# A change to a kernel

A Trainium2 kernel in raw Bass. Each change is traced through the code before it is run; then its result is given, and at the end why.

## The inputs

From the reference program:

~~~python
D_MODEL = 1024
BATCH = 1
SEQ = 256
DEPTH = 1
PLE_DIM = 256
D_POOL = 512
POOL_WINDOWS = (2, 4, 8, 16)
N_POOL_GROUPS = len(POOL_WINDOWS)
POOL_GROUP = D_POOL // N_POOL_GROUPS
D_ATTN = D_MODEL - D_POOL
N_HEADS = 8
HEAD_DIM = D_ATTN // N_HEADS
MOBA_BLOCK = 256
MOBA_TOPK = 3
Q_CHUNK = 32
NUM_BUCKETS = 32
MAX_DISTANCE = 128
D_FF = 2816
CONV_WIDTH = 3
EPS = 1e-6
D_IN = D_POOL + 3 * D_ATTN
DEPTH_2 = 2
N_MEM = 256
N_MIXERS = 3
HEAD_DIM_2 = 64
MIX_HEADS = 12
MIX_WIDTH = MIX_HEADS * HEAD_DIM_2
XA_HEADS = 4
XA_WIDTH = XA_HEADS * HEAD_DIM_2
OUT_IN = MIX_WIDTH + XA_WIDTH
ROPE_THETA = 500000.0
ROT_DIM = HEAD_DIM_2 // 4
LN_EPS = 1e-5
RMS_EPS = 1e-6
DEEPNORM_ALPHA = (2.0 * DEPTH_2) ** 0.25
DEEPNORM_BETA = (8.0 * DEPTH_2) ** -0.25
NSA_KV_HEADS = 4
NSA_GROUP = MIX_HEADS // NSA_KV_HEADS
NSA_KV_WIDTH = NSA_KV_HEADS * HEAD_DIM_2
CMP_LEN = 32
CMP_STRIDE = 16
CMP_HIDDEN = 128
SEL_BLOCK = 64
SEL_TOPK = 16
WINDOW = 512
NSA_QBLOCK = 32
MLA_Q_RANK = 256
def setup_inputs(seed=0):
    out = dict(first_inputs(seed))
    for name, value in second_inputs(seed + 1).items():
        if name != "x":
            out[name + "_2"] = value
    return out
def setup_inputs(seed=0):
    import zlib
    import numpy as np
    out = dict(_drawn_inputs(seed))
    spreads = {}
    factors = {'conv_b': 3.584,
     'nsa_cmp_pe_2': 6.227,
     'mla_q_norm_2': 8.0,
     'mla_kv_norm_2': 8.0,
     'moe_b_grp_2': 6.314,
     'moe_b_exp_2': 8.0}
    for name, (base, spread) in spreads.items():
        noise = np.random.default_rng([zlib.crc32(name.encode()), seed]).standard_normal(out[name].shape)
        drawn = base * np.exp(spread * noise) if base else spread * noise
        out[name] = __import__('jax').numpy.asarray(drawn.astype(out[name].dtype))
    for name, factor in factors.items():
        out[name] = (out[name] * factor).astype(out[name].dtype)
    return out
~~~

## The kernel

This version passes the check below. Parts that the changes do not touch are left out, as marked.

~~~python
from contextlib import ExitStack
import numpy as np
import concourse.bass as bass
from concourse import mybir
F32 = mybir.dt.float32
F32R = mybir.dt.float32r
I32 = mybir.dt.int32
ALU = mybir.AluOpType
ACT = mybir.ActivationFunctionType
AX = mybir.AxisListType
T, D = 256, 1024
KC = 8
BIG = 1.0e30
DFF = 2816
NJ = DFF // 128
ALPHA = 4.0 ** 0.25
CAP = 64
NCMP = 15
TWO_PI_INV = float(np.float32(1.0 / (2.0 * np.pi)))
MAGIC = float(1.5 * 2.0 ** 23)
def two_pi_parts():
    parts, rest = [], 2.0 * np.pi
    for _ in range(4):
        m, e = np.frexp(rest)
        p = np.ldexp(np.floor(m * 512.0) / 512.0, e)
        parts.append(float(p))
        rest -= p
    return parts
# ... lines 29 to 39 left out
    onehot = np.zeros((33, 384), np.float32)
    ok = dist >= 0
    onehot[bucket[ok], j[ok]] = -1.0
# ... lines 43 to 54 left out
    row = np.concatenate([inv, cnt.reshape(-1), rank])
    row = np.broadcast_to(row, (128, row.size))
# ... lines 57 to 61 left out
C_ID, C_MASK, C_COK, C_INV, C_CNT, C_RANK, C_FLIP, C_UP, C_ONE, C_IOTA = 0, 128, 384, 414, 438, 502, 506, 634, 762, 890
C_TWO = C_IOTA + CAP
C_ALL = C_TWO + CAP
class Queue:
    def __init__(self, sem, serial=False):
        self.sem, self.count, self.ops, self.seen = sem, 0, [], {}
        self.serial = serial
    def wait(self, *toks):
        for tok in toks:
            if tok is None:
                continue
            if isinstance(tok, list):
                self.wait(*tok)
                continue
            sem, n = tok
            if self.seen.get(sem.name, 0) < n:
                self.seen[sem.name] = n
                self.ops.append(("wait", sem, n))
    def do(self, fn, *toks, inc=True):
        self.wait(*toks)
        if self.serial and self.count:
            self.wait((self.sem, self.count))
        if not inc:
            self.ops.append(("op", fn, None, 0))
            return None
        self.count += 1
        self.ops.append(("op", fn, self.sem, 1))
        return (self.sem, self.count)
    def dma(self, fn, sem, *toks):
        self.wait(*toks)
        self.ops.append(("op", fn, sem, 16))
# ... lines 93 to 111 left out
    def __init__(self, ap):
        self.ap, self.free = ap, []
        Place.made.append(self)
class Slot:
    def __init__(self, ap, sems):
        self.ap, self.halves = ap, [Place(ap[:, 0:2048]), Place(ap[:, 2048:4096])]
        for h, s in zip(self.halves, sems):
            h.sem, h.n = s, 0
    def give(self, toks):
        for h in self.halves:
            h.free = list(toks)
    free = property(None, give)
class Ring:
    def __init__(self, places):
        self.places, self.at = places, 0
    def take(self):
        p = self.places[self.at % len(self.places)]
        self.at += 1
        return p
def build(nc, ins, out, const, onehot, scratch):
    ctx = ExitStack()
    Place.made.clear()
    with ctx:
        def sb(name, shape, dt=F32):
            return ctx.enter_context(nc.sbuf_tensor(name, shape, dt))
        def sem(name):
            return ctx.enter_context(nc.semaphore(name))
        PE, V, S, G, SP = (Queue(sem(n)) for n in ("s_pe", "s_dve", "s_act", "s_pool", "s_sp"))
        G.serial = V.serial = S.serial = True
        banks = [Place(ctx.enter_context(nc.psum_tensor(f"ps{i}", [128, 512], F32))) for i in range(8)]
        work = Ring(banks[0:4])
        acc = banks[4:8]
        NSLOT = 5
        slots = []
        for i in range(NSLOT):
            if i == NSLOT - 2:
                with ExitStack() as same:
                    cuts = Ring([Place([same.enter_context(nc.sbuf_tensor(f"{n}{j}", [128, 1024], F32R))
# ... lines 150 to 152 left out
        ahead = []
        def fetch(units):
            got = [stream(*u, halves=h) for u, h in units]
            ahead.extend(got)
        def fork(count, tok, short, long):
# ... lines 158 to 194 left out
            return join
        def stream(*parts, halves=False):
            if ahead:
                return ahead.pop(0)
            sl = (mring if halves else wring).take()
            toks = []
            for h, (dst, src) in zip(sl.halves, parts):
                SP.dma(lambda e, d=dst(sl.ap), s=src: e.dma_start(d, s), h.sem,
                       h.free if halves else [o.free for o in sl.halves])
                h.n += 16
                toks.append((h.sem, h.n))
            sl.free = []
            return sl, toks
        def cols(w, kc, n0, n):
            return (lambda a: a[:, 0:kc * n].rearrange("p (c n) -> p c n", c=kc),
                    w[:, n0:n0 + n].rearrange("(c p) n -> p c n", p=128))
        def wview(sl, kc, n):
            return sl.ap[:, 0:kc * n].rearrange("p (c n) -> p c n", c=kc)
        x = sb("x", [128, 2, D])
        with ExitStack() as same:
            hTr, yTr = (same.enter_context(nc.sbuf_tensor(n, [128, KC, T], F32R)) for n in ("hTr", "yTr"))
# ... lines 216 to 219 left out
        colv = sb("colv", [128, 112])
# ... lines 221 to 223 left out
        with ExitStack() as same:
            xgr = [same.enter_context(nc.sbuf_tensor(f"xgr{i}", [128, 2048], F32R)) for i in range(2)]
            whr = [same.enter_context(nc.sbuf_tensor(f"whr{i}", [128, 2, 512], F32R)) for i in range(4)]
            wlr = [same.enter_context(nc.sbuf_tensor(f"wlr{i}", [128, 2, 512], F32R)) for i in range(4)]
        with ExitStack() as same:
            h2h, h2l = (same.enter_context(nc.sbuf_tensor(n, [128, NJ, T], F32R)) for n in ("h2h", "h2l"))
# ... lines 230 to 235 left out
        mv = sb("mv", [128, 2, 2, T])
        wge = sb("wge", [128, 2, KC, 20])
        bge = sb("bge", [128, 2, 20])
        w2c = sb("w2c", [128, 2, 64])
# ... lines 240 to 243 left out
        def sm(n):
            a = small[:, sm_at[0]:sm_at[0] + n]
            sm_at[0] += n
            return a
        ar_at = [0]
        def ar(n):
            a = arena[:, ar_at[0]:ar_at[0] + n]
            ar_at[0] += n
            assert ar_at[0] <= 12360
            return a
        G_MIX, G_FFN, PSC, QN, KN, CW, CB = 0, 8, 16, 20, 22, 23, 89
        s_x, s_cst, s_mem, s_small = sem("s_x"), sem("s_cst"), sem("s_mem"), sem("s_small")
        s_early, s_bias, s_out = sem("s_early"), sem("s_bias"), sem("s_out")
        ar_at[0] = 0
        mem = ar(2 * D).rearrange("p (t d) -> p t d", t=2)
        memT = ar(KC * T).rearrange("p (c t) -> p c t", c=KC)
        qk1 = ar(8 * T).rearrange("p (g t) -> p g t", g=8)
        rows = ar(128)
        relx = ar(8)
        oh = ar(384)
        rb = ar(384)
        pes = ar(128)
        btab = ar(8 * 256).rearrange("p (h s) -> p h s", h=8)
        posi = sm(3).bitcast(I32)
        SP.dma(lambda e: e.dma_start(cst[:, :], const), s_cst)
        SP.dma(lambda e: e.dma_start(mem, ins["mem_2"][0].rearrange("(t p) d -> p t d", p=128)), s_mem)
        SP.dma(lambda e: e.dma_start(x[:, :, :], ins["x"][0].rearrange("(t p) d -> p t d", p=128)), s_x)
        early = 0
        at = 0
        for name, view in (("g_mix_pre", 8), ("g_ffn_pre", 8), ("pool_scale", 4), ("mla_q_norm_2", 2),
                           ("mla_kv_norm_2", 1), ("conv_w", 66), ("conv_b", 22)):
            src = ins[name]
            if name == "conv_w":
                src = src[0].rearrange("k (j p) -> (k j) p", p=128)
            else:
                src = src[0].rearrange("(j p) -> j p", p=128)
            S.dma(lambda e, a=at, v=view, s=src: e.dma_start(rows[a:a + v, :], s), s_early)
            at += view
            early += 16
        NROWS = at
        S.dma(lambda e: e.dma_start(relx[0:32, :], ins["rel_bias"]), s_early)
        S.dma(lambda e: e.dma_start(oh[0:33, :], onehot), s_early)
        for k in range(2):
            S.dma(lambda e, k=k: e.dma_start(pes[16 * k:16 * k + 16, :],
                                             ins["nsa_cmp_pe_2"][0, k].rearrange("(c q) d -> c (q d)", q=2)), s_early)
        early += 16 * 4
        pcol = ins["positions_2"].rearrange("a t -> t a")
        for t in range(2):
            S.dma(lambda e, t=t: e.dma_start(posi[:, t:t + 1], pcol[t * 128:t * 128 + 128, :]), s_early)
        S.dma(lambda e: e.dma_start(posi[0:NCMP, 2:3], pcol[31:256:16, :], allow_slow_non_contiguous=True), s_early)
        early += 16 * 3
        T_early = (s_early, early)
        T_cst, T_x, T_mem = (s_cst, 16), (s_x, 16), (s_mem, 16)
        ns = 0
        for i in range(2):
            S.dma(lambda e, i=i: e.dma_start(wge[:, i, :, 0:4],
                                             ins["moe_w_grp_2"][i].rearrange("(c p) n -> p c n", p=128)), s_small)
            S.dma(lambda e, i=i: e.dma_start(wge[:, i, :, 4:20],
                                             ins["moe_w_exp_2"][i].rearrange("(c p) n -> p c n", p=128)), s_small)
            S.dma(lambda e, i=i: e.dma_start(bge[:, i, 0:4], ins["moe_b_grp_2"][i].partition_broadcast(128)), s_small)
            S.dma(lambda e, i=i: e.dma_start(bge[:, i, 4:20], ins["moe_b_exp_2"][i].partition_broadcast(128)), s_small)
            S.dma(lambda e, i=i: e.dma_start(w2c[:, i, :], ins["nsa_cmp_w2_2"][0, i]), s_small)
            ns += 80
        wpool = ar(4 * 128).rearrange("p (g d) -> p g d", g=4)
        S.dma(lambda e: e.dma_start(wpool, ins["w_pool"][0].rearrange("g c d -> c g d")), s_small)
        ns += 16
        T_small = (s_small, ns)
        def gain(i, row):
            g = gains[i]
            G.dma(lambda e, a=g.ap, r=row: e.dma_start(a[:, :], r.partition_broadcast(128)), g.sem, g.free)
            g.n += 16
            g.free = []
            return g, (g.sem, g.n)
        gp, g0 = gain(0, ins["g_mix_pre"][0]), gain(1, ins["g_mix_post"][0])
        half_pow = sm(8)
        k_pow = G.do(lambda e: e.memset(half_pow, -0.5))
        def rsqrt(dst, src, eps, scale, tok):
            a = V.do(lambda e: e.tensor_scalar(dst, src, scale, eps, ALU.mult, ALU.add), tok)
            n = src.shape[-1]
            return G.do(lambda e: e.tensor_tensor(dst, dst, half_pow[:, 0:n], ALU.pow), a, k_pow)
        sq = sm(8)
        rstd = sm(4)
        mean = sm(4)
        flip = [0]
        def evac(dst, src, tok, scale=None, eng=None):
            if eng is None:
                flip[0] ^= 1
                eng = "S" if flip[0] else "V"
            if eng == "S":
                if scale is None:
                    return S.do(lambda e: e.copy(dst, src), tok)
                return S.do(lambda e: e.mul(dst, src, scale), tok)
            if scale is None:
                return V.do(lambda e: e.tensor_copy(dst, src), tok)
            return V.do(lambda e: e.tensor_scalar(dst, src, scale, None, ALU.mult), tok)
        def evac2(dst, src, tok, scale=None):
            hi, lo = dst
            if scale is None:
                a = S.do(lambda e: e.copy(hi, src), tok)
                return V.do(lambda e: e.tensor_tensor(lo, src, hi.bitcast(F32), ALU.subtract), a)
            a = S.do(lambda e: e.mul(hi, src, scale), tok)
            return V.do(lambda e: e.scalar_tensor_tensor(lo, src, scale, hi.bitcast(F32), ALU.mult, ALU.subtract), a)
        plan, cutq = [], []
        def split():
            if not plan:
                return
            u = plan[0]
            if u["at"] == 0:
                u["sl"], u["wt"] = stream(*u["parts"])
            j, m, sl, pc = u["at"], u["m"], u["sl"], cuts.take()
            hi, lo = (a[:, 0:m] for a in pc.ap)
            src = sl.ap[:, j * m:j * m + m]
            a = S.do(lambda e: e.copy(hi, src), u["wt"], pc.free)
            k = V.do(lambda e: e.tensor_tensor(lo, src, hi.bitcast(F32), ALU.subtract), a, u["wt"])
            u["at"] += 1
# ... lines 359 to 362 left out
        def start(units):
            plan.extend(dict(parts=p, m=m, n=n, at=0) for p, m, n in units)
            for _ in range(4):
                split()
        def by_cols(w, n0, n):
            return [cols(w, KC, n0, n)], 2 * n, KC // 2
        def three(out, l, r, first, last, group=False, inc=False):
            for i, (a, b) in enumerate(((0, 0), (0, 1), (1, 0))):
                d = PE.do(lambda e, a=a, b=b, i=i: e.matmul(out, l[a], r[b], start=first and i == 0, stop=last and i == 2,
                                                            skip_group_check=group), inc=inc and i == 2)
            return d
        def tok3(pair, ltok, n, use):
# ... lines 375 to 389 left out
            return d
        def feat3(pair, ltok, n, chunk, use):
            bks = [work.take() for _ in range(2)]
            PE.wait(ltok, *[b.free for b in bks])
            for j in range(KC // 2):
                pc, k = cutq.pop(0)
                PE.wait(k)
                ds = []
                for c in range(2):
                    for h in range(2):
                        for q in range(2):
                            o = q * n + chunk(c, h)
                            d = three(bks[c].ap[:, h * 256:h * 256 + 256], [a[:, o:o + 128] for a in pc.ap],
                                      [a[:, 2 * j + q, :] for a in pair], j == 0 and q == 0 and h == 0,
                                      j == 3 and q == 1 and h == 1, True, inc=h == 1 and q == 1)
                    ds.append(d)
                pc.free = [d]
                split()
            for c in range(2):
                bks[c].free = [use(c, bks[c].ap, ds[c])]
            return d
        def pairs(c, h):
            return (2 * c + h) * 128
        def turn_row(t, src, dst, tok, eng=None):
            res = []
            for c in range(2):
                bk = work.take()
                PE.wait(tok, bk.free, T_cst)
                for q in range(4):
                    d = PE.do(lambda e, b=bk.ap, q=q, kc=4 * c + q: e.transpose(
# ... lines 420 to 428 left out
            return res
        def turn(src, dst, toks):
            return turn_row(0, src, dst, toks[0]) + turn_row(1, src, dst, toks[1])
        def rms_row(t, src, tok, g, gtok):
            a = S.do(lambda e: e.activation(z[:, t, :], src[:, t, :], ACT.Square, accum_out=sq[:, t:t + 1]), tok)
            r = rsqrt(rstd[:, t:t + 1], sq[:, t:t + 1], 1e-6, 1.0 / D, a)
            k = V.do(lambda e: e.scalar_tensor_tensor(
                z[:, t, :], src[:, t, :], rstd[:, t:t + 1], g.ap[:, :], ALU.mult, ALU.mult), r, gtok)
            g.free = [k]
            return k
        def lin_tok(lT, ltok, kcs, w, n0, n, use):
            sl, wt = stream(cols(w, kcs, n0, n))
            wv = wview(sl, kcs, n)
            for t in range(2):
                bk = work.take()
                PE.wait(ltok, bk.free, wt)
                for k in range(kcs):
                    d = PE.do(lambda e, b=bk.ap, k=k, t=t: e.matmul(
                        b[:, 0:n], lT[:, k, t * 128:t * 128 + 128], wv[:, k, :],
                        start=(k == 0), stop=(k == kcs - 1)), inc=(k == kcs - 1))
                bk.free = [use(t, bk.ap, d)]
            sl.free = [d]
            return d
        def lin_feat(lT, ltok, kcs, w, n0, n, use):
            sl, wt = stream(cols(w, kcs, n0, n))
            wv = wview(sl, kcs, n)
            for c in range(n // 256):
                bk = work.take()
                PE.wait(ltok, bk.free, wt)
                for q in range(2):
                    for k in range(kcs):
                        d = PE.do(lambda e, b=bk.ap, k=k, q=q, c=c: e.matmul(
                            b[:, q * 256:q * 256 + 256], wv[:, k, (2 * c + q) * 128:(2 * c + q) * 128 + 128],
                            lT[:, k, :], start=(k == 0), stop=(k == kcs - 1)), inc=(q == 1 and k == kcs - 1))
                bk.free = [use(c, bk.ap, d)]
            sl.free = [d]
            return d
        def refill():
            while plan and len(cutq) < 4:
                split()
        def out_proj(pair, ltok, use, row):
            tok3(pair, ltok, 512, lambda t, b, tok: use(t, 0, b, tok))
            bks = [work.take() for _ in range(2)]
# ... lines 472 to 484 left out
        def rms_add_row(t, g, gtok, tok):
            a = V.do(lambda e: e.tensor_reduce(sq[:, 4 + t:5 + t], ss4[:, t, :], AX.X, ALU.add), tok)
            r = rsqrt(rstd[:, 2 + t:3 + t], sq[:, 4 + t:5 + t], 1e-6, 1.0 / D, a)
            k = V.do(lambda e: e.scalar_tensor_tensor(
                z[:, t, :], z[:, t, :], rstd[:, 2 + t:3 + t], g.ap[:, :], ALU.mult, ALU.mult), r, gtok)
            g.free = [k]
            return V.do(lambda e: e.tensor_tensor(x[:, t, :], x[:, t, :], z[:, t, :], ALU.add), k)
        ss4 = sm(4).rearrange("p (t h) -> p t h", t=2)
        def keep_sq(t, hf, b, tok):
            a = V.do(lambda e: e.tensor_copy(z[:, t, hf * 512:hf * 512 + 512], b[:, :]), tok)
            jk = Lb.take()
            k = S.do(lambda e: e.activation(jk.ap[:, :], z[:, t, hf * 512:hf * 512 + 512], ACT.Square,
                                            accum_out=ss4[:, t, hf:hf + 1]), a, jk.free)
            jk.free = [k]
            return k
        st = sm(24).rearrange("p (t h s) -> p t h s", t=2, h=2)
        mvv = sm(4).rearrange("p (t s) -> p t s", t=2)
        def add_stats(t, hf, b, tok):
            a = V.do(lambda e: e.scalar_tensor_tensor(
                z[:, t, hf * 512:hf * 512 + 512], x[:, t, hf * 512:hf * 512 + 512], ALPHA, b[:, :],
                ALU.mult, ALU.add), tok)
            V.do(lambda e: e.bn_stats(st[:, t, hf, :], z[:, t, hf * 512:hf * 512 + 512]), a)
            return a
        ln = {}
        def ln_load(i, jn):
            ln[i, jn] = gain(0, ins["ln_g_2"][i, jn]), gain(1, ins["ln_b_2"][i, jn])
        def ln_row(t, i, jn):
            (gg, gt), (gb, bt) = ln[i, jn]
            a = V.do(lambda e: e.bn_aggr(mvv[:, t, :], st[:, t, :, :].rearrange("p h s -> p (h s)")))
            r = rsqrt(rstd[:, t:t + 1], mvv[:, t, 1:2], 1e-5, 1.0, a)
            k = V.do(lambda e: e.tensor_scalar(z[:, t, :], z[:, t, :], mvv[:, t, 0:1], rstd[:, t:t + 1],
                                               ALU.subtract, ALU.mult), r)
            k = V.do(lambda e: e.tensor_tensor(z[:, t, :], z[:, t, :], gg.ap[:, :], ALU.mult), k, gt)
            q = V if t else G
            k2 = q.do(lambda e: e.tensor_tensor(x[:, t, :], z[:, t, :], gb.ap[:, :], ALU.add), k, bt)
            gg.free, gb.free = [k], [*gb.free, k2]
            return k2
        sbank, tbank, obank = Ring(banks[0:3]), Ring(banks[3:6]), Ring(banks[6:8])
        mrs = Ring([Place(sm(6)) for _ in range(4)])
        def attention(jobs, ready, pair_out):
            n = len(jobs)
            for i in range(n + 3):
# ... lines 527 to 582 left out
                if i >= 3:
# ... lines 584 to 588 left out
                    hp, t = j["half"] * 64, j["t"]
                    mm = [(j["v"][q][s], j["T"].ap[:, o * 128:o * 128 + 128]) for o, (q, s) in enumerate(j["todo"])]
                    mm += j.get("extra", [])
                    for o, (l, r) in enumerate(mm):
                        d = PE.do(lambda e, o=o, l=l, r=r, b=ob.ap, hp=hp, t=t, n=len(mm): e.matmul(
                            b[hp:hp + 64, t * 128:t * 128 + 128], l, r, start=(o == 0), stop=(o == n - 1)),
# ... lines 595 to 598 left out
        def pair_jobs(heads, make):
            jobs = []
            for h in range(heads):
                for t in range(2):
                    j = make(h, t)
                    j.update(t=t, half=h % 2, pair=h // 2, first=(h % 2 == 0 and t == 0), last=(h % 2 == 1 and t == 1))
                    jobs.append(j)
            return jobs
        def msk(t):
            return (mask[:, 128:256], 128) if t == 0 else (mask[:, 0:256], 256)
        T_memT = turn(mem, memT, [T_mem, T_mem])
        T_mk = []
        def mem_kv(i):
            w = ins["mem_w_kv_2"][i]
            def keep_k(c, b, tok, i=i):
                k = evac(mkT[:, i, :, :], b[:, :].rearrange("p (c t) -> p c t", c=2), tok)
                T_mk.append(k)
                return k
            def keep_v(t, b, tok, i=i):
                k = evac(mv[:, i, t, :], b[:, 0:256], tok)
                T_mk.append(k)
                return k
            lin_feat(memT, T_memT, KC, w, 0, 256, keep_k)
            T_mem_done = lin_tok(memT, T_memT, KC, w, 256, 256, keep_v)
        mem_kv(0)
        bk = work.take()
        PE.wait(T_early, T_cst)
        d1 = PE.do(lambda e, b=bk.ap: e.transpose(b[:, 0:NROWS], rows[0:NROWS, :], ident[0:NROWS, 0:NROWS]))
        T_col = V.do(lambda e, b=bk.ap: e.tensor_copy(colv[:, 0:NROWS], b[:, 0:NROWS]), d1)
        bk.free = [T_col]
        ang = sm(72).rearrange("p (k n) -> p k n", k=3)
        trig = sm(144).rearrange("p (q k n) -> p q k n", q=2, k=3)
        kk_ = sm(72).rearrange("p (k n) -> p k n", k=3)
        posf = sm(3)
        inv = cst[:, C_INV:C_INV + 24]
        a0 = V.do(lambda e: e.memset(posf, 0.0))
        V.do(lambda e: e.tensor_copy(posf[:, 0:2], posi[:, 0:2]), T_early, a0)
        a0 = V.do(lambda e: e.tensor_copy(posf[0:NCMP, 2:3], posi[0:NCMP, 2:3]))
        for k in range(3):
            a1 = V.do(lambda e, k=k: e.tensor_scalar(ang[:, k, :], inv, posf[:, k:k + 1], None, ALU.mult), a0, T_cst)
        for q, shift in ((0, 0.25), (1, 0.0)):
            b1 = V.do(lambda e, s=shift: e.tensor_scalar(kk_, ang, TWO_PI_INV, s, ALU.mult, ALU.add), a1)
            b1 = V.do(lambda e: e.tensor_scalar(kk_, kk_, MAGIC, None, ALU.add), b1)
            b1 = V.do(lambda e: e.tensor_scalar(kk_, kk_, MAGIC, None, ALU.subtract), b1)
            cur = ang
            for part in two_pi_parts():
                b1 = V.do(lambda e, q=q, c=cur, p=part: e.scalar_tensor_tensor(
                    trig[:, q, :, :], kk_, -p, c, ALU.mult, ALU.add), b1)
                cur = trig[:, q, :, :]
            if q == 0:
                b1 = V.do(lambda e: e.tensor_scalar(trig[:, 0, :, :], trig[:, 0, :, :], float(np.pi / 2), None,
                                                    ALU.add), b1)
            b1 = V.do(lambda e, q=q: e.tensor_scalar(trig[:, q, :, :], trig[:, q, :, :], 3.14159, -3.14159,
                                                     ALU.min, ALU.max), b1)
        T_trig = S.do(lambda e: e.activation(trig, trig, ACT.Sin), b1)
        def rope(x1, x2, k, lo, hi, heads, tmp, tok, p=128):
# ... lines 655 to 657 left out
                c, s = c.unsqueeze(1), s.unsqueeze(1)
            c, s = c.broadcast_to([p, *heads, n]), s.broadcast_to([p, *heads, n])
            V.wait(tok, T_trig)
            V.do(lambda e: e.tensor_tensor(tmp[0], x1, c, ALU.mult))
            V.do(lambda e: e.tensor_tensor(tmp[1], x2, s, ALU.mult))
            V.do(lambda e: e.tensor_tensor(tmp[2], x1, s, ALU.mult))
            a = V.do(lambda e: e.tensor_tensor(tmp[3], x2, c, ALU.mult))
            V.do(lambda e: e.tensor_tensor(x1, tmp[0], tmp[1], ALU.subtract), a)
            return V.do(lambda e: e.tensor_tensor(x2, tmp[2], tmp[3], ALU.add))
        a = G.do(lambda e: e.memset(relx[32:33, :], 1.0))
        bk = work.take()
        d = PE.do(lambda e, b=bk.ap: e.matmul(b[0:8, 0:384], relx[0:33, :], oh[0:33, :], start=True, stop=True),
                  T_early, a, bk.free)
        k = V.do(lambda e, b=bk.ap: e.tensor_copy(rb[0:8, :], b[0:8, 0:384]), d)
        bk.free = [k]
        S.dma(lambda e: e.dma_start(scratch, rb[0:8, :]), s_bias, k)
        for h in range(8):
            src = bass.AP(scratch.tensor, scratch.offset + h * 384, [[1, 128], [1, 256]])
            S.dma(lambda e, h=h, src=src: e.dma_start(qk1[:, h, :], src), s_bias, (s_bias, 16))
        T_hT = turn(z, (hTr, yTr), [rms_row(t, x, T_x, *gp) for t in range(2)])
        gf = gain(0, ins["g_ffn_pre"][0])
        w_in, w_up, w_down, w_n = ins["w_in"][0], ins["w_up"][0], ins["w_down"][0], ins["nsa_w_in_2"][0]
        start([by_cols(w_in, n0, 512) for n0 in (0, 512, 1024, 1536)]
              + [by_cols(ins["w_out"][0], n0, 512) for n0 in (0, 512)]
              + [([(lambda a, gv=gv: a[:, 0:4096].rearrange("p (c n) -> p c n", c=8)[:, :, gv * 256:gv * 256 + 256],
                    w_up[:, gv * DFF + u * 256:gv * DFF + u * 256 + 256].rearrange("(c p) n -> p c n", p=128))
                   for gv in range(2)], 1024, 4) for u in range(NJ // 2)]
              + [([(lambda a, n=n: a[:, 0:n * 1024].rearrange("p (c n) -> p c n", c=n),
                    w_down[u * 512:u * 512 + n * 128, :].rearrange("(c p) n -> p c n", p=128))], 1024, n)
                 for u, n in ((u, min(4, NJ - 4 * u)) for u in range(6))]
              + [by_cols(ins["w_ple_gate"][0], n0, 512) for n0 in (0, 512)]
              + [by_cols(w_n, c * 512, 512 if c < 5 else 36) for c in range(6)]
              + [by_cols(ins["w_out_2"][0], n0, 512) for n0 in (0, 512)])
        mem_kv(1)
        T_bias = []
        for c in range(4):
            bk = work.take()
            d = PE.do(lambda e, b=bk.ap, c=c: e.matmul(
                b[:, :], cst[:, C_FLIP:C_FLIP + 128], qk1[:, 2 * c:2 * c + 2, :], start=True, stop=True),
                (s_bias, 16 * 9), T_cst, bk.free)
            k = V.do(lambda e, b=bk.ap, c=c: e.tensor_copy(
                btab[:, 2 * c:2 * c + 2, :], b[:, :].rearrange("p (h s) -> p h s", h=2)), d)
# ... lines 700 to 702 left out
        bk = work.take()
        d = PE.do(lambda e, b=bk.ap: e.transpose(b[:, 0:32], pes[0:32, :], ident[0:32, 0:32]), bk.free)
        T_peT = V.do(lambda e, b=bk.ap: e.tensor_copy(peT, b[:, 0:32]), d)
        bk.free = [T_peT]
        cbias = sm(30).rearrange("p (t n) -> p t n", t=2)
        T_cb = V.do(lambda e: e.tensor_scalar(cbias, cok, -1.0, BIG, ALU.add, ALU.mult))
        uT = ar(4 * T).rearrange("p (g t) -> p g t", g=4)
        pA = ar(T)
        pB = ar(T)
        qT, kT = qk1[:, 0:4, :], qk1[:, 4:8, :]
        vt = ar(2 * 512).rearrange("p (t d) -> p t d", t=2)
        toks = {"u": [], "q": [], "k": [], "v": []}
        def keep(dst, key, scale=None):
            def use(c, b, tok):
                k = evac(dst[:, 2 * c:2 * c + 2, :], b[:, :].rearrange("p (c t) -> p c t", c=2),
                         [tok, T_bias], scale)
                toks[key].append(k)
                return k
            return use
# ... lines 722 to 724 left out
        def keep_vt(t, b, tok):
            k = evac(vt[:, t, :], b[:, :], tok)
            toks["v"].append(k)
            return k
        tok3((hTr, yTr), T_hT, 512, keep_vt)
        T_y = []
        def moba(h, t):
            w = 128 * (t + 1)
            r, c = 64 * (h % 2), h // 2
            bt = btab[:, h, 128:256] if t == 0 else btab[:, h, :]
            return dict(S=[(qT[r:r + 64, c, t * 128:t * 128 + 128], kT[r:r + 64, c, 0:w], w, bt, None)],
                        v=[[vt[:, s, h * 64:h * 64 + 64] for s in range(2)]])
        def moba_out(p, b, tok):
            k = evac2([yTr[:, 4 + p, :], hTr[:, 4 + p, :]], b[:, 0:256], tok)
            T_y.append(k)
            return k
        T_pool = []
        for g in range(4):
            src, tok = uT[:, g, :], toks["u"]
            for s in range(g + 1):
                sh = 1 << s
                dst = (pA, pB)[s % 2]
                G.do(lambda e, d=dst, c=src, sh=sh: e.tensor_copy(d[:, 0:sh], c[:, 0:sh]), tok)
                G.do(lambda e, d=dst, c=src, sh=sh: e.tensor_tensor(d[:, sh:T], c[:, sh:T], c[:, 0:T - sh], ALU.add))
                src = dst
            cn = cst[:, C_CNT + g * 16:C_CNT + g * 16 + 16]
            G.do(lambda e, c=src, cn=cn: e.tensor_tensor(c[:, 0:16], c[:, 0:16], cn, ALU.mult))
            G.do(lambda e, c=src, g=g: e.tensor_scalar(c[:, 16:T], c[:, 16:T], 0.5 ** (g + 1), None, ALU.mult))
            T_pool.append(G.do(lambda e, c=src, g=g: e.tensor_tensor(uT[:, g, :], c, uT[:, g, :], ALU.subtract)))
        V.wait(T_bias)
        attention(pair_jobs(8, moba), toks["q"] + toks["k"] + toks["v"], moba_out)
        for g in range(4):
            bk = work.take()
            d = PE.do(lambda e, b=bk.ap, g=g: e.matmul(b[:, 0:256], wpool[:, g, :], uT[:, g, :], start=True, stop=True),
                      T_pool[g], T_small, bk.free)
            k = evac2([yTr[:, g, :], hTr[:, g, :]], bk.ap[:, 0:256], [d, T_col], colv[:, PSC + g:PSC + g + 1])
            bk.free = [k]
            T_y.append(k)
        yk, T_h2 = [], []
        def keep_y(t, hf, b, tok):
            k = keep_sq(t, hf, b, tok)
            yk.append(k)
            return k
        def row_y(t):
            T_h2.append(rms_row(t, x, rms_add_row(t, *g0, yk), *gf))
        out_proj((yTr, hTr), T_y, keep_y, row_y)
        T_h2 = turn(z, (hTr, yTr), T_h2)
        refill()
        g1 = gain(1, ins["g_ffn_post"][0])
        ar_at[0] = 0
        ar_at[0] = 2 * NJ * T
        pT = ar(2 * T).rearrange("p (c t) -> p c t", c=2)
        ar_at[0] = 0
        sgm = ar(2 * D).rearrange("p (t d) -> p t d", t=2)
        zf = z[:, :, :].rearrange("p t d -> p (t d)")
        cbs = Ring([Place(zf[:, i * T:i * T + T]) for i in range(3)])
        gbs = Ring([Place(zf[:, (3 + i) * T:(3 + i) * T + T]) for i in range(3)])
        pin = zf[:, 6 * T:8 * T].rearrange("p (t d) -> p t d", t=2)
        s_p = sem("s_p")
        SP.dma(lambda e: e.dma_start(pin, ins["p"][0, 0].rearrange("(t p) d -> p t d", p=128)), s_p, T_h2)
        T_f = []
        for u in range(NJ // 2):
            def conv(q, b, d, u=u):
                j = 2 * u + q
                cb, gb = cbs.take(), gbs.take()
                w = [colv[:, CW + i * NJ + j:CW + i * NJ + j + 1] for i in range(3)]
                bias = colv[:, CB + j:CB + j + 1]
                c, g = cb.ap, gb.ap
                a = S.do(lambda e: e.activation(c, b[:, 0:256], ACT.Identity, bias=bias, scale=w[2]), d, cb.free, yk)
                a = V.do(lambda e: e.scalar_tensor_tensor(
                    c[:, 1:T], b[:, 0:T - 1], w[1], c[:, 1:T], ALU.mult, ALU.add), a)
                a = V.do(lambda e: e.scalar_tensor_tensor(
                    c[:, 2:T], b[:, 0:T - 2], w[0], c[:, 2:T], ALU.mult, ALU.add), a)
                a = S.do(lambda e: e.activation(g, c, ACT.Gelu_apprx_tanh), a, gb.free)
                cb.free = [a]
                free = V.do(lambda e: e.tensor_tensor(g, g, b[:, 256:512], ALU.mult), a)
                a = S.do(lambda e: e.copy(h2h[:, j, :], g), free)
                a = G.do(lambda e: e.tensor_tensor(h2l[:, j, :], g, h2h[:, j, :].bitcast(F32), ALU.subtract), a)
                gb.free = [a]
                T_f.append(a)
                return free
            feat3((hTr, yTr), T_h2, 512, lambda c, h: h * 256 + c * 128, conv)
        bk = work.take()
        PE.wait((s_p, 16), bk.free)
        for q in range(4):
            d = PE.do(lambda e, b=bk.ap, q=q: e.transpose(
                b[:, q * 128:q * 128 + 128], pin[:, q % 2, (q // 2) * 128:(q // 2) * 128 + 128], ident), inc=(q == 3))
        T_pT = evac(pT, bk.ap[:, :].rearrange("p (c t) -> p c t", c=2), d)
        bk.free = [T_pT]
        PE.wait(*[b.free for b in acc])
        def down_rows(j, pc, k, outs):
            PE.wait(k, T_f[j])
            for o in outs:
                t, hf = o // 2, o % 2
                d = three(acc[o].ap[:, :], [a[:, j, t * 128:t * 128 + 128] for a in (h2h, h2l)],
                          [a[:, hf * 512:hf * 512 + 512] for a in pc.ap], j == 0, j == NJ - 1, inc=o == outs[-1])
            return d
        for j in range(NJ - 4):
            pc, k = cutq.pop(0)
            pc.free = [down_rows(j, pc, k, range(4))]
# ... lines 825 to 827 left out
        for t in range(2):
            for q, (pc, k) in enumerate(pcs):
                d = down_rows(NJ - 4 + q, pc, k, (2 * t, 2 * t + 1))
            for hf in range(2):
                fk.append(keep_sq(t, hf, acc[2 * t + hf].ap, d))
# ... lines 833 to 836 left out
        ln_load(0, 0)
        T_x2T = turn(x, (hTr, yTr), T_x2)
        refill()
        def keep_sg(t, hf, b, tok):
            k = S.do(lambda e: e.activation(sgm[:, t, hf * 512:hf * 512 + 512], b[:, :], ACT.Sigmoid), tok)
            return k
        out_proj((hTr, yTr), T_x2T, keep_sg, lambda t: None)
        refill()
        T_sg = (S.sem, S.count)
# ... lines 846 to 863 left out
        sl.free = [d]
        def cross(i, xqT, tok):
            def make(h, t):
                r, c = 64 * (h % 2), h // 2
                return dict(S=[(xqT[r:r + 64, c, t * 128:t * 128 + 128], mkT[r:r + 64, i, c, :], 256, None, None)],
                            v=[[mv[:, i, s, h * 64:h * 64 + 64] for s in range(2)]])
            def fin(p, b, tok2):
                k = evac2([yTr[:, 6 + p, :], hTr[:, 6 + p, :]], b[:, 0:256], tok2)
                T_y.append(k)
                return k
            attention(pair_jobs(4, make), [*tok, *T_mk], fin)
        def turn_cols(src, c0, chunks, dst, tok, scale=None, step=128):
            res = []
            for c in range(0, chunks, 2):
# ... lines 878 to 902 left out
        def bc(a, n=4):
            return a.unsqueeze(2).broadcast_to([128, 2, n])
        def first_max(dst, src, mx, tok):
            a = V.do(lambda e: e.tensor_reduce(mx, src, AX.X, ALU.max), tok)
            a = V.do(lambda e: e.tensor_tensor(c4, src, bc(mx), ALU.is_equal), a)
            a = V.do(lambda e: e.tensor_tensor(c4, c4, rank, ALU.mult), a)
            a = V.do(lambda e: e.tensor_reduce(r2[4], c4, AX.X, ALU.max), a)
            return V.do(lambda e: e.tensor_tensor(dst, c4, bc(r2[4]), ALU.is_equal), a)
        most = sm(1)[0:1, :]
        most_i = sm(1).bitcast(I32)[0:1, :]
        pos = sm(32)
        def moe(i, tok, after):
            lgT = Lb.take()
            for t in range(2):
# ... lines 917 to 978 left out
            def unit(kind, ex):
                w = ins[{"g": "moe_w_gate_2", "u": "moe_w_up_2", "d": "moe_w_down_2"}[kind]][i, ex]
                n = w.shape[1]
                return [(lambda a, h=h: a[:, h * 2048:h * 2048 + 2048].rearrange("p (c n) -> p c n", n=n),
                         w[h * (w.shape[0] // 2):(h + 1) * (w.shape[0] // 2), :].rearrange("(c p) n -> p c n", p=128))
                        for h in range(2)]
# ... lines 985 to 990 left out
            def weights(kind, ex):
                assert todo.pop(0) == (kind, ex)
                sl, wt = stream(*unit(kind, ex), halves=True)
                return sl, wt, wview(sl, 4, 1024) if kind == "d" else wview(sl, KC, 512)
# ... lines 995 to 1024 left out
                    def keep():
                        v = xg.ap.rearrange("p (e k h s) -> p h k e s", e=2, k=KC, h=2)
                        b4 = bk.ap[:, :].rearrange("p (c e s) -> p c e s", c=4, e=2)
                        part = [[v[:, h, 4 * hf:4 * hf + 4, ee, :] for h in range(2)] for ee in range(2)]
                        for ee, (hi, lo) in enumerate(part):
                            k = S.do(lambda e, hi=hi, ee=ee: e.copy(hi, b4[:, :, ee, :]), d, xg.free)
                        V.wait(k)
                        for ee, (hi, lo) in enumerate(part):
                            k = V.do(lambda e, hi=hi, lo=lo, ee=ee: e.tensor_tensor(
                                lo, b4[:, :, ee, :], hi.bitcast(F32), ALU.subtract))
                        bk.free = [k]
                        ks.append(k)
                    return keep
                def way_back(p):
                    bk, bt = ur.take(), bts.take()
                    PE.wait(bk.free, kG)
                    for t in range(2):
                        d = PE.do(lambda e, b=bk.ap, t=t: e.transpose(
                            b[:, t * 128:t * 128 + 128], Pg4[:, t, 2 * p:2 * p + 2, :].rearrange("p e s -> p (e s)"),
                            ident), inc=(t == 1))
                    kb = evac(bt.ap, bk.ap[:, 0:256], [d, *bt.free], eng="S")
                    bk.free = [kb]
                    bts_of[p] = (bt, kb)
# ... lines 1048 to 1096 left out
                def scatter(p, ye, ky, bt, kb):
                    PE.wait(ky, kb)
                    if p == 0:
                        PE.wait(*[b.free for b in acc])
                    for o in range(4):
                        t, hf = o // 2, o % 2
                        d = PE.do(lambda e, o=o, t=t, hf=hf: e.matmul(
                            acc[o].ap[:, :], bt.ap[:, t * 128:t * 128 + 128], ye.ap[:, hf * 512:hf * 512 + 512],
                            start=(p == 0), stop=(p == 7)), inc=(o == 3))
                    ye.free, bt.free = [d], [d]
# ... lines 1107 to 1249 left out
        NP = 2600
# ... lines 1251 to 1265 left out
            def keep_pj(t, b, tok, c=c, n=n):
                k = evac(pj[:, t, c * 512:c * 512 + n], b[:, 0:n], [tok, *T_ar])
                pv.append(k)
                return k
# ... lines 1270 to 1340 left out
        bk = work.take()
# ... lines 1342 to 1346 left out
        bk.free = [T_kcT]
# ... lines 1348 to 1392 left out
        def nsa(h, t):
            mk, w = msk(t)
            r, c, kv = 64 * (h % 2), h // 2, h // 3
            q = qT2[r:r + 64, c, t * 128:t * 128 + 128]
            return dict(
                S=[(q, ksT[r:r + 64, kv + 1 - h % 2, 0:w], w, mk, sgt[:, t, 3 * h + 1:3 * h + 2]),
                   (q, kwT[r:r + 64, kv + 1 - h % 2, 0:w], w, mk, sgt[:, t, 3 * h + 2:3 * h + 3])],
                v=[[pj[:, s, 1536 + kv * 64:1536 + kv * 64 + 64] for s in range(2)],
                   [pj[:, s, 2048 + kv * 64:2048 + kv * 64 + 64] for s in range(2)]],
                extra=[(kcm[1][0:NCMP, kv, :], PcT[h][0:NCMP, t * 128:t * 128 + 128])])
        def mix_out(p, b, tok):
            k = evac2([yTr[:, p, :], hTr[:, p, :]], b[:, 0:256], tok)
            T_y.append(k)
            return k
# ... lines 1407 to 1409 left out
        def join(i):
            def use(t, hf, b, tok):
                return add_stats(t, hf, b, tok)
            res = []
            out_proj((yTr, hTr), list(T_y), use, lambda t: res.append(ln_row(t, i, 0)))
            ln_load(i, 1)
            return res
# ... lines 1417 to 1449 left out
            def keep_pm(t, b, tok, n0=n0, n=n):
                k = evac(pm[:, t, n0:n0 + n], b[:, 0:n], [tok, *T_xb])
                pv2.append(k)
                return k
# ... lines 1454 to 1462 left out
        jk.free = [a]
# ... lines 1464 to 1474 left out
        bk = work.take()
# ... lines 1476 to 1482 left out
        bk.free = [k]
        T_cq.append(k)
        bk = work.take()
# ... lines 1486 to 1491 left out
        bk.free = [k]
# ... lines 1493 to 1543 left out
        def mla(h, t):
            mk, w = msk(t)
            return dict(S=[(qT3[0:96, h, t * 128:t * 128 + 128], kT3[0:96, h, 0:w], w, mk, None)],
                        v=[[vm[:, s, h, :] for s in range(2)]])
# ... lines 1548 to 1552 left out
        for t in range(2):
            SP.dma(lambda e, t=t: e.dma_start(out[0, t * 128:t * 128 + 128, :], x[:, t, :]), s_out, T_fin[t])
        SP.wait((s_out, 32))
        block = ctx.enter_context(nc.Block())
        @block.sync
        def _(e):
            SP.emit(e)
        @block.tensor
        def _(e):
            PE.emit(e)
        @block.vector
        def _(e):
            V.emit(e)
        @block.scalar
        def _(e):
            S.emit(e)
        @block.gpsimd
        def _(e):
            G.emit(e)
_INS = ["x", "p", "rel_bias", "g_mix_pre", "g_mix_post", "g_ffn_pre", "g_ffn_post", "w_in", "w_pool", "pool_scale",
# ... lines 1573 to 1576 left out
def kernel(**inputs):
# ... lines 1578 to 1583 left out
    def give(name, a):
        arrays[name] = a
        return nc.dram_tensor(name, a.shape, _mybir.dt.from_np(a.dtype), kind="ExternalInput").ap()
    for name in _INS:
        args[name] = give(f"in_{name}", _np.ascontiguousarray(inputs[name]))
    cst, onehot = constants()
    cst_d, oh_d = give("const_rows", cst), give("const_onehot", onehot)
    scratch = nc.dram_tensor("bias_rows", (8, 384), F32, kind="Internal").ap()
    out = nc.dram_tensor("out", (1, T, D), F32, kind="ExternalOutput").ap()
# ... lines 1593 to 1596 left out
~~~

## The check

Each version is built for the chip and then run in the instruction-level simulator with its race detector on. The run must end, and the outputs must be finite and agree with the reference within bounds. A version can fail by a data race, a semaphore race, a deadlock, NaN or inf, wrong values, a read of memory that it has not written, or a refusal by the build. The simulator fills memory that was never written with NaN and refuses most reads of bytes that still belong to an earlier tile. The race detector takes semaphore waits and drains, with what follows from them, as order. Queue order serves between TensorE's matmuls and transposes, except in the row-tile case below; on another engine it does not order a compute instruction's write after an earlier compute instruction's read, whatever the distance. It also counts as data races, when nothing orders them, two engines on one PSUM bank and 32-partition quadrant, reads included; two matmuls from different row tiles of one tiling mode into one bank and quadrant; and two Pool instructions in which different Q7 cores both read or both write the same 16 partitions, the cores being counted from each operand's start partition. A wait on an engine's compute instruction covers its earlier compute instructions. Most reads of SBUF or PSUM bytes last written under another tensor's name are refused, padding included.

## Change 1, to the kernel above

~~~diff
--- before.py
+++ after.py
@@ -267,6 +267,7 @@
         posi = sm(3).bitcast(I32)
         SP.dma(lambda e: e.dma_start(cst[:, :], const), s_cst)
         SP.dma(lambda e: e.dma_start(mem, ins["mem_2"][0].rearrange("(t p) d -> p t d", p=128)), s_mem)
+        fetch([([cols(ins["mem_w_kv_2"][0], KC, 0, 256)], False)])
         SP.dma(lambda e: e.dma_start(x[:, :, :], ins["x"][0].rearrange("(t p) d -> p t d", p=128)), s_x)
         early = 0
         at = 0
@@ -277,20 +278,20 @@
                 src = src[0].rearrange("k (j p) -> (k j) p", p=128)
             else:
                 src = src[0].rearrange("(j p) -> j p", p=128)
-            S.dma(lambda e, a=at, v=view, s=src: e.dma_start(rows[a:a + v, :], s), s_early)
+            SP.dma(lambda e, a=at, v=view, s=src: e.dma_start(rows[a:a + v, :], s), s_early)
             at += view
             early += 16
         NROWS = at
-        S.dma(lambda e: e.dma_start(relx[0:32, :], ins["rel_bias"]), s_early)
-        S.dma(lambda e: e.dma_start(oh[0:33, :], onehot), s_early)
+        SP.dma(lambda e: e.dma_start(relx[0:32, :], ins["rel_bias"]), s_early)
+        SP.dma(lambda e: e.dma_start(oh[0:33, :], onehot), s_early)
         for k in range(2):
-            S.dma(lambda e, k=k: e.dma_start(pes[16 * k:16 * k + 16, :],
+            SP.dma(lambda e, k=k: e.dma_start(pes[16 * k:16 * k + 16, :],
                                              ins["nsa_cmp_pe_2"][0, k].rearrange("(c q) d -> c (q d)", q=2)), s_early)
         early += 16 * 4
         pcol = ins["positions_2"].rearrange("a t -> t a")
         for t in range(2):
-            S.dma(lambda e, t=t: e.dma_start(posi[:, t:t + 1], pcol[t * 128:t * 128 + 128, :]), s_early)
-        S.dma(lambda e: e.dma_start(posi[0:NCMP, 2:3], pcol[31:256:16, :], allow_slow_non_contiguous=True), s_early)
+            SP.dma(lambda e, t=t: e.dma_start(posi[:, t:t + 1], pcol[t * 128:t * 128 + 128, :]), s_early)
+        SP.dma(lambda e: e.dma_start(posi[0:NCMP, 2:3], pcol[31:256:16, :], allow_slow_non_contiguous=True), s_early)
         early += 16 * 3
         T_early = (s_early, early)
         T_cst, T_x, T_mem = (s_cst, 16), (s_x, 16), (s_mem, 16)
@@ -308,13 +309,12 @@
         S.dma(lambda e: e.dma_start(wpool, ins["w_pool"][0].rearrange("g c d -> c g d")), s_small)
         ns += 16
         T_small = (s_small, ns)
-        def gain(i, row):
+        def gain(i, row, after=None):
             g = gains[i]
-            G.dma(lambda e, a=g.ap, r=row: e.dma_start(a[:, :], r.partition_broadcast(128)), g.sem, g.free)
+            G.dma(lambda e, a=g.ap, r=row: e.dma_start(a[:, :], r.partition_broadcast(128)), g.sem, g.free, after)
             g.n += 16
             g.free = []
             return g, (g.sem, g.n)
-        gp, g0 = gain(0, ins["g_mix_pre"][0]), gain(1, ins["g_mix_post"][0])
         half_pow = sm(8)
         k_pow = G.do(lambda e: e.memset(half_pow, -0.5))
         def rsqrt(dst, src, eps, scale, tok):
@@ -620,9 +620,12 @@
                 return k
             lin_feat(memT, T_memT, KC, w, 0, 256, keep_k)
             T_mem_done = lin_tok(memT, T_memT, KC, w, 256, 256, keep_v)
+        gp = gain(0, ins["g_mix_pre"][0], T_mem)
+        T_z = [rms_row(t, x, T_x, *gp) for t in range(2)]
         mem_kv(0)
+        T_hT = turn(z, (hTr, yTr), T_z)
         bk = work.take()
-        PE.wait(T_early, T_cst)
+        PE.wait(T_early, T_cst, bk.free)
         d1 = PE.do(lambda e, b=bk.ap: e.transpose(b[:, 0:NROWS], rows[0:NROWS, :], ident[0:NROWS, 0:NROWS]))
         T_col = V.do(lambda e, b=bk.ap: e.tensor_copy(colv[:, 0:NROWS], b[:, 0:NROWS]), d1)
         bk.free = [T_col]
@@ -670,12 +673,11 @@
                   T_early, a, bk.free)
         k = V.do(lambda e, b=bk.ap: e.tensor_copy(rb[0:8, :], b[0:8, 0:384]), d)
         bk.free = [k]
-        S.dma(lambda e: e.dma_start(scratch, rb[0:8, :]), s_bias, k)
+        G.dma(lambda e: e.dma_start(scratch, rb[0:8, :]), s_bias, k)
         for h in range(8):
             src = bass.AP(scratch.tensor, scratch.offset + h * 384, [[1, 128], [1, 256]])
-            S.dma(lambda e, h=h, src=src: e.dma_start(qk1[:, h, :], src), s_bias, (s_bias, 16))
-        T_hT = turn(z, (hTr, yTr), [rms_row(t, x, T_x, *gp) for t in range(2)])
-        gf = gain(0, ins["g_ffn_pre"][0])
+            G.dma(lambda e, h=h, src=src: e.dma_start(qk1[:, h, :], src), s_bias, (s_bias, 16))
+        g0, gf = gain(1, ins["g_mix_post"][0]), gain(0, ins["g_ffn_pre"][0])
         w_in, w_up, w_down, w_n = ins["w_in"][0], ins["w_up"][0], ins["w_down"][0], ins["nsa_w_in_2"][0]
         start([by_cols(w_in, n0, 512) for n0 in (0, 512, 1024, 1536)]
               + [by_cols(ins["w_out"][0], n0, 512) for n0 in (0, 512)]
@@ -783,27 +785,39 @@
         s_p = sem("s_p")
         SP.dma(lambda e: e.dma_start(pin, ins["p"][0, 0].rearrange("(t p) d -> p t d", p=128)), s_p, T_h2)
         T_f = []
-        for u in range(NJ // 2):
-            def conv(q, b, d, u=u):
+        def conv(u, two):
+            at = []
+            for q, (b, d, free) in enumerate(two):
                 j = 2 * u + q
-                cb, gb = cbs.take(), gbs.take()
                 w = [colv[:, CW + i * NJ + j:CW + i * NJ + j + 1] for i in range(3)]
-                bias = colv[:, CB + j:CB + j + 1]
-                c, g = cb.ap, gb.ap
-                a = S.do(lambda e: e.activation(c, b[:, 0:256], ACT.Identity, bias=bias, scale=w[2]), d, cb.free, yk)
-                a = V.do(lambda e: e.scalar_tensor_tensor(
-                    c[:, 1:T], b[:, 0:T - 1], w[1], c[:, 1:T], ALU.mult, ALU.add), a)
-                a = V.do(lambda e: e.scalar_tensor_tensor(
-                    c[:, 2:T], b[:, 0:T - 2], w[0], c[:, 2:T], ALU.mult, ALU.add), a)
-                a = S.do(lambda e: e.activation(g, c, ACT.Gelu_apprx_tanh), a, gb.free)
-                cb.free = [a]
-                free = V.do(lambda e: e.tensor_tensor(g, g, b[:, 256:512], ALU.mult), a)
-                a = S.do(lambda e: e.copy(h2h[:, j, :], g), free)
-                a = G.do(lambda e: e.tensor_tensor(h2l[:, j, :], g, h2h[:, j, :].bitcast(F32), ALU.subtract), a)
+                at.append((j, b, d, free, cbs.take(), gbs.take(), w, colv[:, CB + j:CB + j + 1]))
+            k = [S.do(lambda e, b=b, c=cb.ap, w=w, bias=bias: e.activation(
+                c, b[:, 0:256], ACT.Identity, bias=bias, scale=w[2]), d, cb.free, T_col)
+                for j, b, d, free, cb, gb, w, bias in at]
+            for sh in (1, 2):
+                k = [V.do(lambda e, b=b, c=cb.ap, w=w, sh=sh: e.scalar_tensor_tensor(
+                    c[:, sh:T], b[:, 0:T - sh], w[2 - sh], c[:, sh:T], ALU.mult, ALU.add), k[q])
+                    for q, (j, b, d, free, cb, gb, w, bias) in enumerate(at)]
+            k = [S.do(lambda e, c=cb.ap, g=gb.ap: e.activation(g, c, ACT.Gelu_apprx_tanh), k[q], gb.free)
+                 for q, (j, b, d, free, cb, gb, w, bias) in enumerate(at)]
+            for q, (j, b, d, free, cb, gb, w, bias) in enumerate(at):
+                cb.free = [k[q]]
+                k[q] = V.do(lambda e, b=b, g=gb.ap: e.tensor_tensor(g, g, b[:, 256:512], ALU.mult), k[q])
+                free.append(k[q])
+            for q, (j, b, d, free, cb, gb, w, bias) in enumerate(at):
+                a = S.do(lambda e, j=j, g=gb.ap: e.copy(h2h[:, j, :], g), k[q])
+                a = G.do(lambda e, j=j, g=gb.ap: e.tensor_tensor(
+                    h2l[:, j, :], g, h2h[:, j, :].bitcast(F32), ALU.subtract), a)
                 gb.free = [a]
                 T_f.append(a)
-                return free
-            feat3((hTr, yTr), T_h2, 512, lambda c, h: h * 256 + c * 128, conv)
+        for u in range(NJ // 2):
+            two = []
+            def take(c, b, d, u=u, two=two):
+                two.append((b, d, []))
+                if c == 1:
+                    conv(u, two)
+                return two[c][2]
+            feat3((hTr, yTr), T_h2, 512, lambda c, h: h * 256 + c * 128, take)
         bk = work.take()
         PE.wait((s_p, 16), bk.free)
         for q in range(4):
~~~

### Trace

1. The diff, hunk by hunk.
- H1: `fetch` streams `mem_w_kv_2[0]` columns 0..256 before x is loaded; it touches a weight slot, its semaphore and `ahead`.
- H2: the 14 `s_early` DMAs move from S to SP, with the same destinations.
- H3: `gain` takes `after`; the early gains for `gp` and `g0` go.
- H4: `gp` is loaded after `T_mem`, `rms_row` runs before `mem_kv(0)`, `T_hT` is built after it, and the `rows` transpose gets `bk.free`.
- H5: the `scratch` store and the eight `qk1` loads move from S to G; `g0` and `gf` are loaded there.
- H6: `conv` processes both banks of a `feat3` together, in stages; the wait on `yk` becomes `T_col`.

2. H1: does the fetched slot reach the right consumer? `fetch` unpacks `u = [cols(...)]` with `h = False`, so `stream` gets one (dst, src) pair and `ahead` is still empty. It takes the first wide slot, with an empty `free`, adds 16, and appends `(sl, toks)`. Before `mem_kv(0)` come `turn(mem, ...)`, `gain` and `rms_row`, and the printed `gain` and `rms_row` have no `stream` call. `lin_feat` in `mem_kv(0)` asks for `cols(w, KC, 0, 256)` with the same w and pops it: 8*256 = 2048 columns, one half. It waits `wt` and sets `sl.free = [d]`. `lin_tok` then finds `ahead` empty. The order of slots is unchanged.

3. H2: is the count still right? There are seven row vectors (112), plus 4*16 and 3*16, giving 224. All 14 DMAs increment `s_early`, and every waiter uses `T_early`, the full 224. The Trainium skill's DMA page says only the full count shows that all data landed; this is the full count. The destinations `rows`, `relx[0:32]`, `oh`, `pes` and `posi` have no earlier printed writer. The SP queue has only unblocked DMAs before these, so none is held back. Plain copies from SP are legal.

4. H3 and H4, gain 0: `Queue.dma` takes `*toks`, and `wait` skips None, so default calls behave as before. `gp` waits `(s_mem, 16)`, which an unblocked SP DMA provides. Could the later `gf` load race with the old readers or with a waiter on `g.sem` at 16? `rms_row` leaves `g.free = [k]`, k being the t = 1 multiply; V ran the wait for 16 before that. `gf` waits k and only then raises the semaphore to 32. Both are ordered.

5. z in H4: S writes z and `sq`, the V op in `rsqrt` waits that, G's pow waits V and `k_pow`, and the final V multiply waits G. The overwrite of z by V therefore follows the S write. `sq`, `rstd` and `half_pow` are defined above this point. The printed ops from here to the old position (mem_kv, colv, trig, bias) do not write z, hTr or yTr. The PE transposes receive `T_z`. The inside of `turn_row` is partly left out, but its printed head waits `tok, bk.free, T_cst`.

6. Work banks: `turn(mem)` takes 0..3; `lin_feat` takes index 4 (bank 0), `lin_tok` 5 and 6 (banks 1, 2), `turn(z)` 7..10 (banks 3, 0, 1, 2). The `rows` transpose takes index 11, bank 3, last used by the first group of `turn(z)`. That evacuation is recent, and the old code had no `bk.free` here; would PE overwrite bank 3 while it is read? The changed line `PE.wait(T_earl‌y, T_cst, bk.free)` closes it. The relative-bias matmul takes index 12, bank 0, and has `bk.free` too. `mem_kv(1)` and the `T_bias` loop also wait `bk.free`.

7. H5: the store waits k, V's copy into `rb`, and adds 16. The first load waits `(s_bias, 16)` before any load has been issued, so only the store can meet it. After that `seen` drops the wait, and program order on G has already passed it. The PE reader waits 144 = 16*9, the final total. The store no longer sits on S, but no S instruction relied on it. Is there a cycle through G? The G queue holds memset, gain, two pows, the `relx` memset, then the store waiting V's k. That k needs PE, which needs the `relx` memset, earlier on G, and the `turn(z)` evacuations, which need the two pows, earlier too. No cycle. `g0` goes to a gain buffer with no previous user, and `rms_add_row` waits its token.

8. H6, the bank frees: at c = 0 `take` returns an empty list, stored as `bks[0].free = [list]`. Would a later wait see it empty? At c = 1 `conv` appends V's multiply token to the same list objects before `feat3` returns. `wait` recurses into lists, and no `work` bank is waited on between the two calls. The first re-take of those banks sees both tokens.

9. H6, ring buffers: u = 0 takes cb0, cb1; u = 1 takes cb2, cb0; u = 2 takes cb1, cb2; u = 10 (the last) takes tickets 20, 21, again two different places of three. The two places in one batch never coincide. Reuse of cb0 at u = 1 waits its gelu token, saved in `cb.free` before `k[q]` is overwritten. The gelu's write to g waits `gb.free`, the G subtract that reads g last. That subtract waits S's copy, which waits V's multiply. T_f receives j = 2u then 2u + 1, so `T_f[j]` in `down_rows` keeps its index.

10. H6, values: `sh = 1` uses `b[:, 0:T-1]` with w[1], `sh = 2` uses `b[:, 0:T-2]` with w[0], as before. The loop variables b, c, w, sh, j and g are bound as lambda defaults. `k[q]` inside each comprehension reads the old list, since assignment follows evaluation. The in-place updates of c follow each other by tokens and serial V.

11. H6, PSUM: the PSUM page counts two engines on one bank and quadrant as a collision, reads included. S reads bank A, then bank B. V's first read of A waits k[0], while S may be on B, a different bank. V's read of B waits k[1]. Gelu touches no PSUM; the multiplies are on V. S begins on A after ds[0], when PE can only be writing B. The next PE use waits V's multiply, which follows S's read of that bank.

12. The removed `yk`: it guarded the writes of cb into z against `keep_sq`. d comes from PE after `PE.wait(ltok)` with T_h2, the evacuations of the transposes of z. Those follow `rms_row`, which follows `rms_add_row`, whose `tensor_reduce` waits `yk` through its `tok`. The guard survives transitively. `T_col` covers the colv reads. `pin` occupies 6T..8T, apart from cbs and gbs.

13. Names: the build scope gains `two`, `take` and `T_z`. No printed later line reads an earlier object called `two` or `take`; left-out lines cannot be judged here.

14. Weighing: no fault was found. The riskiest new access is the `rows` transpose into bank 3 just after `turn(z)`, closed by the added `bk.free`; next is the deferred free list, closed by `free.append(k[q])`. A small doubt remains over the omitted lines. The forecast is a pass.

Verdict before the run: it passes the check (chance of passing: 88 in 100).

### Result

The version passed the check.

## Why change 1 passed

A near version failed with a data race:

~~~text
PsumBankConflict: PSUM bank conflict (core 0): Activation READ(ps3) and the earlier PE WRITE(ps3) both use PSUM bank 3, partitions 0-31, and nothing orders them: the earlier instruction is PE instruction #65 and engine Activation is only synchronized with PE instructions through #52.
Prior Instruction I-894 :  PE Matmult wait:S[s_early]>=224 out=[dt.float32@ps3_set:[[512, 128], [1, 111]]] in=[dt.float32@cst_set:[[1018, 111], [1, 111]], dt.float32@arena_set+6144:[[12360, 111], [1, 128]]] start_tensor_calc=True stop_tensor_calc=True is_transpose=True tile_size=(128, 128) tile_position=(0, 0)  update:S[s_pe]++1
[cut]
~~~

From that version to this one:

~~~diff
--- before.py
+++ after.py
@@ -626,5 +626,5 @@
         T_hT = turn(z, (hTr, yTr), T_z)
         bk = work.take()
-        PE.wait(T_early, T_cst)
+        PE.wait(T_early, T_cst, bk.free)
         d1 = PE.do(lambda e, b=bk.ap: e.transpose(b[:, 0:NROWS], rows[0:NROWS, :], ident[0:NROWS, 0:NROWS]))
         T_col = V.do(lambda e, b=bk.ap: e.tensor_copy(colv[:, 0:NROWS], b[:, 0:NROWS]), d1)
~~~

The easiest place to break is the `rows` transpose, because the moved `T_hT = turn(z, (hTr, yTr), T_z)` now runs just before it. By the ring count, `turn(mem, ...)` takes banks 0 to 3, `mem_kv(0)` takes 0, 1, 2, `turn(z, ...)` takes 3, 0, 1, 2, and the transpose takes bank 3.

Before the change, bank 3 had last been used by `turn(mem, ...)`. PE had already waited for those evacuations through `ltok` = `T_memT` in `mem_kv(0)`, so the missing `bk.free` did no harm. Now its last reader is an evacuation from `turn(z, ...)`, and `T_early, T_cst` cover only DMAs. The added `PE.wait(T_early, T_cst, bk.free)` supplies the order.

The near version differs only in that argument. Its message names the transpose writing ps3 (111 columns on 128 partitions, `wait:S[s_early]>=224`) against an Activation read of ps3, with Activation synchronized with PE only through #52 while the write is #65. The reader instruction is cut off; it is likely the `turn(z, ...)` evacuation.

The rule comes from the check's text and the PSUM page: two engines on one bank and quadrant need an order, reads included.

On a chip. No chip run of this version is shown, and a pass in the simulator leaves that open.

The trace in hindsight. The forecast was right. Step 6 decided it, and its bank count agrees with ps3 in the near message. Its reason stands without `turn_row`'s hidden lines, except that the return of `bk.free` there is unseen.

Step 11 is false in "PE can only be writing B": PE may by then have finished B and be writing the next unit's pair of work banks. Bank A stays safe, because its reuse waits the token appended to `free`.

Steps 5, 6 and 12 rest partly on `turn_row`, and step 12 also on `out_proj`; step 13 leaves the new names open over left-out lines. The pass settles these for the simulator's run. The other counts hold: 14 DMAs and 224, 16*9 = 144, tickets 20 and 21 of three places.

To carry over. When work that takes PSUM banks is moved ahead of a use that lacks a `bk.free` wait, count the ring again to find the bank's new last reader, and check that some wait of the writing engine covers that reader.
